# A change to a kernel

A Trainium2 kernel in Tile. Each change is traced through the code before it is run; then its result is given, and at the end why.

## The inputs

From the reference program:

~~~python
D_MODEL = 2048
BATCH = 1
SEQ = 512
DEPTH = 2
CHUNK = 64
Q_BLOCK = 128
N_A = DEPTH // 2
N_B = DEPTH - N_A
RWKV_HEAD = 64
RWKV_HEADS = D_MODEL // RWKV_HEAD
DECAY_LORA = max(32, int(round(1.8 * D_MODEL ** 0.5 / 32)) * 32)
AAA_LORA = max(32, int(round(1.8 * D_MODEL ** 0.5 / 32)) * 32)
GN_EPS = 64e-5
DIFF_HEADS = D_MODEL // 256
DIFF_HEAD_DIM = D_MODEL // DIFF_HEADS // 2
SUBLN_EPS = 1e-5
DEEPNORM_ALPHA = (2.0 * DEPTH) ** 0.25
DEEPNORM_BETA = (8.0 * DEPTH) ** -0.25
LN_EPS = 1e-5
kernel_name = "yoco_rwkv7_diffattn_deepnorm"
_drawn_inputs = setup_inputs
def setup_inputs(seed: int = 0) -> dict:
    key = jax.random.key(seed)
    ks = jax.random.split(key, 32)
    C, H, N, dh = D_MODEL, RWKV_HEADS, RWKV_HEAD, DIFF_HEAD_DIM
    f32 = jnp.float32
    nrm = lambda k, shape, s: jax.random.normal(k, shape, f32) * s
    return {
        "x": jax.random.normal(ks[0], (BATCH, SEQ, C), f32),
        "a_mu_proj": jax.random.uniform(ks[1], (N_A, 4, C), f32),
        "a_mu_lora": jax.random.uniform(ks[2], (N_A, 2, C), f32),
        "a_w_in": nrm(ks[3], (N_A, 4, C, C), C ** -0.5),
        "a_w0": jax.random.uniform(ks[4], (N_A, C), f32, -6.0, 0.0),
        "a_w1": nrm(ks[5], (N_A, C, DECAY_LORA), C ** -0.5),
        "a_w2": nrm(ks[6], (N_A, DECAY_LORA, C), 0.1 * DECAY_LORA ** -0.5),
        "a_a0": nrm(ks[7], (N_A, C), 0.5),
        "a_a1": nrm(ks[8], (N_A, C, AAA_LORA), C ** -0.5),
        "a_a2": nrm(ks[9], (N_A, AAA_LORA, C), 0.3 * AAA_LORA ** -0.5),
        "a_k_k": 0.85 + nrm(ks[10], (N_A, C), 0.05),
        "a_k_a": 1.0 + nrm(ks[11], (N_A, C), 0.05),
        "a_r_k": -0.04 + nrm(ks[12], (N_A, H, N), 0.1),
        "a_gn_g": 1.0 + nrm(ks[13], (N_A, C), 0.05),
        "a_gn_b": nrm(ks[14], (N_A, C), 0.01),
        "a_w_out": nrm(ks[15], (N_A, C, C), C ** -0.5 * DEEPNORM_BETA),
        "w_k_shared": nrm(ks[16], (C, C), C ** -0.5),
        "w_v_shared": nrm(ks[17], (C, C), C ** -0.5),
        "b_w_qg": nrm(ks[18], (N_B, C, 2 * C), C ** -0.5),
        "b_lambda": nrm(ks[19], (N_B, 4, dh), 0.1),
        "b_subln_g": 1.0 + nrm(ks[20], (N_B, 2 * dh), 0.05),
        "b_w_out": nrm(ks[21], (N_B, C, C), C ** -0.5 * DEEPNORM_BETA),
        "ln_g": 1.0 + nrm(ks[22], (DEPTH, C), 0.05),
        "ln_b": nrm(ks[23], (DEPTH, C), 0.01),
    }
def setup_inputs(seed=0):
    import zlib
    import numpy as np
    out = dict(_drawn_inputs(seed))
    spreads = {}
    factors = {'a_mu_lora': 5.817,
     'a_w1': 8.0,
     'a_w2': 8.0,
     'a_a1': 2.852,
     'a_a2': 2.835,
     'a_k_k': 7.453,
     'a_k_a': 6.206,
     'a_gn_g': 6.546,
     'a_gn_b': 25.435,
     'b_lambda': 8.0,
     'b_subln_g': 8.0,
     'ln_b': 3.693}
    for name, (base, spread) in spreads.items():
        noise = np.random.default_rng([zlib.crc32(name.encode()), seed]).standard_normal(out[name].shape)
        drawn = base * np.exp(spread * noise) if base else spread * noise
        out[name] = __import__('jax').numpy.asarray(drawn.astype(out[name].dtype))
    for name, factor in factors.items():
        out[name] = (out[name] * factor).astype(out[name].dtype)
    return out
~~~

## The kernel

This version passes the check below. Parts that the changes do not touch are left out, as marked.

~~~python
import math
from contextlib import ExitStack
import numpy as np
import concourse.bass as bass
import concourse.tile as tile
from concourse import mybir
from concourse._compat import with_exitstack
F32 = mybir.dt.float32
F32R = mybir.dt.float32r
I32 = mybir.dt.int32
AF = mybir.ActivationFunctionType
ALU = mybir.AluOpType
AX = mybir.AxisListType
PSUM = bass.MemoryType.PSUM
DRAM = bass.MemoryType.DRAM
P = 128
C = 2048
T = 512
NT = C // P
HALF = 8
L = 64
NCH = T // L
NPAIR = NT
GRP = 4
LORA = 96
K0 = math.exp(-0.5)
ALPHA = (2.0 * 2) ** 0.25
LN_EPS = 1e-5
GN_EPS = 64e-5
SUBLN_EPS = 1e-5
NH = 8
WL = 3
DH = 128
SCALE = DH ** -0.5
LAM_INIT = 0.8 - 0.6 * math.exp(-0.3 * 1)
RSQRT_SEED = float(0x5F1FFFF9)
RS_C = -0.703952253 * 0.375
C_ID, C_ONE, C_CEN, C_LE, C_LT, C_HS, C_Q, C_OB, C_SC, C_DIST = 0, 128, 256, 384, 448, 512, 514, 518, 646, 1158
N_DIST = 128 + 256 + 384 + 512
N_CONST = C_DIST + N_DIST
VECS = ["mu0", "mu1", "mu2", "mu3", "ml0", "ml1", "w0", "a0", "kk", "ka", "rk", "gg", "gb", "lg0", "lg1", "lb0", "lb1"]
def const_table():
    t = np.zeros((P, N_CONST), np.float32)
    i = np.arange(P)
    same = (i[:, None] // L == i[None, :] // L).astype(np.float32)
    t[:, C_ID:C_ID + P] = np.eye(P)
    t[:, C_ONE:C_ONE + P] = 1.0
    t[:, C_OB:C_OB + P] = same
    t[:, C_CEN:C_CEN + P] = np.eye(P) - same / L
    j = (i % L)[:, None]
    s = np.arange(L)[None, :]
    t[:, C_LE:C_LE + L] = j <= s
    t[:, C_LT:C_LT + L] = j < s
    t[:, C_HS] = i < L
    t[:, C_HS + 1] = i >= L
    t[:, C_Q:C_Q + 4] = i[:, None] // (L // 2) == np.arange(4)[None, :]
    t[:, C_SC:C_SC + T] = (np.arange(T) % L != 0)[None, :]
    o = C_DIST
    for b in range(4):
        n = (b + 1) * P
        tq = b * P + i[:, None]
        tk = np.arange(n)[None, :]
        d = np.abs(tq - tk).astype(np.float32)
        d[(tk // L) > (tq // L)] = 1e30
        t[:, o:o + n] = d
        o += n
    return t
class Fill:
    def __init__(self):
        self.t, self.jobs = 0, []
    def add(self, job, delay=0):
        self.jobs.append([self.t + delay, job])
    def tick(self):
        self.t += 1
        for j in list(self.jobs):
            if j[0] <= self.t:
                try:
                    j[0] = self.t + next(j[1])
                except StopIteration:
                    self.jobs.remove(j)
    def drain(self):
        while self.jobs:
            self.tick()
@with_exitstack
def trunk(ctx, tc, xT, wts, vecs, wa1, wa2, lamb, subg, consts, outT):
    nc = tc.nc
    V, S, G = nc.vector, nc.scalar, nc.gpsimd
    fill = Fill()
    def mm(*args, **kw):
        tc.keep_in_program_order(nc.tensor.matmul(*args, **kw))
    def transpose(*args):
        tc.keep_in_program_order(nc.tensor.transpose(*args))
    def dma(dst, src):
        tc.keep_in_program_order(nc.sync.dma_start(dst, src))
    def dma_x(dst, src):
        tc.keep_in_program_order(G.dma_start(dst, src))
    const = ctx.enter_context(tc.tile_pool(name="const", bufs=1))
    dram = ctx.enter_context(tc.tile_pool(name="dram", bufs=1, space=DRAM))
    wp = ctx.enter_context(tc.tile_pool(name="wp", bufs=2))
    xa = ctx.enter_context(tc.tile_pool(name="xa", bufs=NT))
    ps_mm = ctx.enter_context(tc.tile_pool(name="ps_mm", bufs=2, space=PSUM))
    cst = const.tile([P, C_OB], F32, name="cst")
    ident = cst[:, C_ID:C_ID + P]
    ones = cst[:, C_ONE:C_ONE + P]
    onesr = const.tile([P, P], F32R, name="onesr")
    cen = cst[:, C_CEN:C_CEN + P]
    m_le = cst[:, C_LE:C_LE + L]
    m_lt = cst[:, C_LT:C_LT + L]
    hsel = cst[:, C_HS:C_HS + 2]
    quad = cst[:, C_Q:C_Q + 4]
    vec = const.tile([P, len(VECS), NT], F32, name="vec")
    def vcol(name, m):
        k = VECS.index(name)
        return vec[:, k, m:m + 1]
    blocks = [(wts[f"in{i}"], m) for i in range(4) for m in range(NT)] + [(wts["oa"], m) for m in range(NT)]
    order = []
    for h in range(NH):
        order += [(h, kind, e) for kind in ("kvqg" if h < NH - 2 else "kvq") for e in range(2)]
    order += [(h, "g", e) for h in (NH - 2, NH - 1) for e in range(2)]
    blocks += [(wts[kind], 2 * h + e) for h, kind, e in order]
    blocks += [(wts["ob"], m) for m in range(NT)]
    paired = [i * NT for i in range(4)] + [5 * NT]
    QT = 4
    quarters = []
    for b in range(len(blocks)):
        if b in paired:
            quarters += [(b + e, q) for q in range(4) for e in range(2)]
# ... lines 128 to 132 left out
    def w_load(first=False):
        if loaded[0] < len(halves):
            b, hf = halves[loaded[0]]
            loaded[0] += 1
            w, m = blocks[b]
            raws[b, hf] = wp.tile([P, HALF, P], F32, tag="wraw", name="wraw", bufs=WL)
            if first:
                pieces.extend((raws[b, hf][:, k:k + QT], w[m, :, hf * HALF + k:hf * HALF + k + QT, :])
                              for k in range(0, HALF, QT))
            else:
                S.dma_start(raws[b, hf], w[m, :, hf * HALF:(hf + 1) * HALF, :])
    def w_split(i):
        if i < len(quarters):
            b, q = quarters[i]
            k = q % 2 * QT
            raw = raws[b, q // 2][:, k:k + QT]
            hi = wp.tile([P, QT, P], F32R, tag="whi", name="whi", bufs=3)
            lo = wp.tile([P, QT, P], F32R, tag="wlo", name="wlo", bufs=3)
            S.copy(hi, raw)
            V.tensor_sub(lo, raw, hi.bitcast(F32))
            wparts[b, q] = (hi, lo)
            if q % 2:
                w_load()
    at = [0]
    def step(ps, b, kt, xparts):
        k = kt % QT
        if k == 0:
            w_split(place[b, kt // QT] + 2)
        hi, lo = wparts[b, kt // QT]
        xh, xl = xparts[kt]
        mm(ps, lhsT=hi[:, k, :], rhs=xh, start=(kt == 0), stop=False)
        mm(ps, lhsT=hi[:, k, :], rhs=xl, start=False, stop=False)
        mm(ps, lhsT=lo[:, k, :], rhs=xh, start=False, stop=(kt == NT - 1))
    def product(xparts, after=None):
        ps = ps_mm.tile([P, T], F32, tag="mm", name="mm")
        for kt in range(NT):
            step(ps, at[0], kt, xparts)
            if after is not None:
                after(kt)
            fill.tick()
        at[0] += 1
        return ps
    def products(xparts, n, begin, end, make=None, after=None):
        first = 0
        if at[0] in paired:
            pss = [ps_mm.tile([P, T], F32, tag="mm", name="mm") for _ in range(2)]
            for e in range(2):
                begin(e)
            for kt in range(NT + 1):
                if make is not None:
                    make()
                if kt < NT:
                    step(pss[0], at[0], kt, xparts)
                    fill.tick()
                if kt == NT - 1:
                    end(0, pss[0])
                if kt:
                    step(pss[1], at[0] + 1, kt - 1, xparts)
                    fill.tick()
            end(1, pss[1])
            at[0] += 2
            first = 2
        for p in range(first, n):
            begin(p)
            end(p, product(xparts, after if p == n - 1 else None))
    def split(src, pool):
        hi = pool.tile([P, T], F32R, tag="xh", name="xh")
        lo = pool.tile([P, T], F32R, tag="xl", name="xl")
        S.copy(hi, src)
        V.tensor_sub(lo, src, hi.bitcast(F32))
        return hi, lo
    def rsqrt(src, pool, shape, tag, bufs=2, act=False):
        def t(n):
            return pool.tile(shape, F32, tag=tag + n, name="nr" + n, bufs=bufs)
        def square(dst, y, scale):
            if act:
                S.activation(dst, y, AF.Square, scale=scale)
            else:
                V.scalar_tensor_tensor(dst, y, scale * scale, y, ALU.mult, ALU.mult)
        y, u = t("y"), t("u")
        V.tensor_scalar(y.bitcast(I32), src.bitcast(I32), -0.5, RSQRT_SEED, ALU.mult, ALU.add)
        square(u, y, 1.0)
        V.tensor_mul(u, u, src)
        V.scalar_tensor_tensor(y, u, -2.38924456, y, ALU.add, ALU.mult)
        square(u, y, 0.703952253)
        V.tensor_mul(u, u, src)
        V.scalar_tensor_tensor(u, u, -10.0 / 3.0, u, ALU.add, ALU.mult)
        V.scalar_tensor_tensor(y, u, 5.0, y, ALU.add, ALU.mult)
        return y
    def x_tile(m, first=False):
        xt = (p0 if first else pm).tile([P, T + 1], F32, tag="xin", name="xin", bufs=6 if first else 3)
        (dma if first else dma_x)(xt, xT[m])
        return xt
    def mix(xt, i, m, on_pool):
        sc, mu = omu[:, i, m:m + 1], vec[:, i, m:m + 1]
        xp = xt[:, 0:T]
        t = pm.tile([P, T], F32, tag="xm", name="xm", bufs=3)
        S.mul(t, xt[:, 1:T + 1], sc)
        if on_pool:
            G.tensor_scalar(xp, xp, mu, 0.0, ALU.mult, ALU.add)
            G.tensor_add(t, t, xp)
        else:
            V.scalar_tensor_tensor(t, xp, mu, t, ALU.mult, ALU.add)
        return t
    class Mixed:
        def __init__(self, i, every=2):
            self.i, self.every, self.parts, self.x = i, every, [], []
        def make(self):
            m = len(self.parts)
            while len(self.x) < min(m + 4, NT):
                self.x.append(x_tile(len(self.x), self.i == 0))
            lo = xa.tile([P, T], F32R, tag="xl", name="xl")
            hi = xa.tile([P, T], F32R, tag="xh", name="xh")
            raw = mix(self.x[m], self.i, m, m > 1 and m % 2 == 1 if self.i == 0 else m % 3 == 2)
            S.copy(hi, raw)
            V.tensor_sub(lo, raw, hi.bitcast(F32))
            self.parts.append((hi, lo))
        def early(self, kt):
            if kt % self.every == 0:
                self.make()
        def late(self):
            if len(self.parts) < NT:
                self.make()
    def dtile(name, shape):
        return dram.tile(shape, F32, name=name)
    def dtiles(name, shape):
        return [dtile(f"{name}{p}", shape) for p in range(NPAIR)]
# ... lines 260 to 264 left out
    NSYS = GRP * 2 * NCH
    H2 = L // 2
# ... lines 267 to 271 left out
    lo_, hi_ = slice(0, L), slice(L, P)
    HEADS = ((0, lo_), (1, hi_))
    done = set()
    def until(*keys):
        while not all(k in done for k in keys):
            yield 1
    def ch(t):
        return t.rearrange("p (c t) -> p c t", t=L)
    def over(m, shape):
        return m.rearrange("p (o t) -> p o t", o=1).broadcast_to(shape)
    ctxM = ExitStack()
    pm = ctxM.enter_context(tc.tile_pool(name="pm", bufs=1))
    ctx1 = ExitStack()
    pl1 = ctx1.enter_context(tc.tile_pool(name="pl1", bufs=1))
    ps_b = [ctx1.enter_context(tc.tile_pool(name="ps_k", bufs=6, space=PSUM))]
    def big():
        return ps_b[0].tile([P, T], F32, tag="big", name="big")
    h_w, h_a = [], []
    warm = pl1.tile([P, 1], F32, name="warm")
    G.memset(warm, 0.0)
    S.activation(warm, warm, AF.Tanh)
    scm = pl1.tile([P, T], F32, name="scm")
    ctx0 = ExitStack()
    p0 = ctx0.enter_context(tc.tile_pool(name="p0", bufs=1))
    w2t = {}
    def load_w2(p):
        w2s = pl1.tile([LORA, 2, P], F32, tag="w2s", name="w2s", bufs=2)
        dma(w2s, wa2[:, :, p * P:(p + 1) * P])
        w2t[p] = w2s
    def parts(src, pool, shape, tag, bufs):
        hi = pool.tile(shape, F32R, tag=tag + "h", name="hi", bufs=bufs)
        lo = pool.tile(shape, F32R, tag=tag + "l", name="lo", bufs=bufs)
        S.copy(hi, src)
        V.tensor_sub(lo, src, hi.bitcast(F32))
        return hi, lo
    def mm3(ps, a, b, start=True, stop=True):
        mm(ps, lhsT=a[0], rhs=b[0], start=start, stop=False)
        mm(ps, lhsT=a[0], rhs=b[1], start=False, stop=False)
        mm(ps, lhsT=a[1], rhs=b[0], start=False, stop=stop)
    def low_rank():
        def load(m):
            raw = p0.tile([P, 2, 2, LORA], F32, tag="w1", name="w1r", bufs=1)
            dma(raw, wa1[:, m:m + 2])
            return raw
# ... lines 316 to 343 left out
        t = pm.tile([P, T], F32, tag="xm", name="xm", bufs=3)
# ... lines 345 to 347 left out
        done.add("lora")
    def store_r(p, rs):
        yield 3
        dma(d_r[p], rs)
        done.add(("r", p))
# ... lines 353 to 362 left out
    omu = const.tile([P, 6, NT], F32, name="omu")
    V.tensor_scalar(omu, vec[:, 0:6], -1.0, 1.0, ALU.mult, ALU.add)
    der = const.tile([P, 4, NT], F32, name="der")
# ... lines 366 to 376 left out
    onesb = pl1.tile([P, P], F32, name="onesb")
# ... lines 378 to 380 left out
    def begin_r(p):
        if p == NPAIR - 2:
            load_w2(0)
    def end_r(p, ps):
        rs = p0.tile([P, T], F32, tag="rs", name="rs", bufs=2)
        S.copy(rs, ps)
        fill.add(store_r(p, rs))
# ... lines 388 to 391 left out
    p1 = ctx1.enter_context(tc.tile_pool(name="p1", bufs=1))
    ctxI = ExitStack()
    inv = ctxI.enter_context(tc.tile_pool(name="inv", bufs=1, side="right"))
    bda = inv.tile([P, 4, P], F32, name="bda")
    bdx2 = inv.tile([P, 4, P], F32, name="bdx2")
    bd1 = [p1.tile([P, NCH, P], F32, name=f"bd1{i}") for i in range(2)]
    for t_ in bd1:
        G.memset(t_, 0.0)
    def t1(name, bufs=1):
        return p1.tile([P, T], F32, tag=name, name=name, bufs=bufs)
    pre = {}
    def decay(p):
# ... lines 404 to 409 left out
        pw = big()
        mm3(pw, (w2h[:, 0], w2l[:, 0]), h_w)
        sg = t1("sg")
        S.activation(sg, pw, AF.Tanh, scale=0.5, bias=der[:, 0, p:p + 1])
# ... lines 414 to 416 left out
        gx = p1.tile([P, NCH, L + 1], F32, tag="gx", name="gx", bufs=2)
# ... lines 418 to 420 left out
        S.activation(gi, cs, AF.Exp, scale=K0)
# ... lines 422 to 425 left out
        S.activation(ta, pa, AF.Tanh, scale=0.5, bias=der[:, 1, p:p + 1])
        kp = t1("kp", 2)
        S.activation(kp, ta, AF.Identity, scale=der[:, 2, p:p + 1], bias=der[:, 3, p:p + 1])
        AR = p1.tile([P, 2, T], F32, tag="AR1", name="AR1", bufs=2)
        V.tensor_mul(ch(AR[:, 1]), ch(rt), gx[:, :, 1:L + 1])
        kz = p1.tile([P, 2 * T + NCH], F32, tag="kz", name="kz", bufs=2)
        V.tensor_copy(kz[:, 2 * T:], gx[:, :, L:L + 1].rearrange("p c o -> p (c o)"))
        pre[p] = (rt, gx, gi, ta, kp, AR, kz)
    def phase1(p, ks):
# ... lines 435 to 438 left out
        S.activation(sq, ks, AF.Square, scale=vcol("kk", p))
        V.tensor_mul(kp, ks, kp)
        yield 2
        pn = big()
        for b in range(4):
            mm(pn[:, 2 * b:2 * b + 2], lhsT=sq[:, b * P:(b + 1) * P], rhs=hsel, start=True, stop=True)
        nv = p1.tile([P, 8], F32, tag="nv", name="nv", bufs=2)
        rb = p1.tile([P, 8, L], F32, tag="rb", name="rb")
        with tc.high_priority():
            V.tensor_scalar_max(nv, pn[:, 0:8], 1e-24)
            rn = rsqrt(nv, p1, [P, 8], "n8")
            S.mul(rb, rn.rearrange("p (b o) -> p b o", o=1).broadcast_to([P, 8, L]), RS_C)
        V.scalar_tensor_tensor(rt, rt, vcol("rk", p), kp, ALU.mult, ALU.mult)
        rkh = p1.tile([P, T], F32R, tag="kkn", name="rkh")
        rkl = p1.tile([P, T], F32R, tag="sq", name="rkl")
        S.copy(rkh, rt)
        V.tensor_sub(rkl, rt, rkh.bitcast(F32))
        yield 7 if p < NPAIR - 2 else 10
        po = big()
        mm(po, lhsT=onesr, rhs=rkh, start=True, stop=False)
        mm(po, lhsT=onesr, rhs=rkl, start=False, stop=True)
        S.copy(kz[:, T:2 * T], po)
        bd = bd1[p % 2]
# ... lines 462 to 468 left out
        for h, r in HEADS:
            V.scalar_tensor_tensor(bd[r, :, h * L:(h + 1) * L], ch(kk[r]), 0.5, ch(gi[r]), ALU.mult, ALU.mult)
        done.add(("kk", p))
        yield 7 if p < NPAIR - 2 else 10
        V.tensor_mul(kz[:, 0:T], kp, gi)
        dma(d_ar[p], AR)
        yield 1
        ab = p1.tile([P, 2, NCH, L], F32, tag="ab", name="ab", bufs=2)
# ... lines 477 to 496 left out
    NS = 4
    def solve(g):
        yield from until(("p1", g * GRP + GRP - 1))
        yield 6
        z = inv.tile([P, H2, H2], F32, tag="z", name="z")
        at_ = inv.tile([P, H2, H2], F32, tag="at", name="at")
# ... lines 503 to 507 left out
        for j in range(H2 - 1):
            n = j + 1
            ni = H2 - 1 - j
            tm = inv.tile([P, 256], F32, tag="tm", name="tm")
# ... lines 512 to 516 left out
        zt = inv.tile([P, H2, H2], F32, tag="at", name="zt")
# ... lines 518 to 523 left out
    def join(g):
        yield from until(("inv", g))
        yield 6
        def sets(ap):
            return ap.rearrange("(e s) j t -> (s j) e t", s=4)
        def diagonal(dst, src):
            G.tensor_tensor(dst.rearrange("p e (s t) -> p e s t", t=H2),
                            src.rearrange("p e (o t) -> p e o t", o=1).broadcast_to([P, NS, 4, H2]),
                            quad.rearrange("p (a s b) -> p a s b", a=1, b=1).broadcast_to([P, NS, 4, H2]), ALU.mult)
        def small(name):
            return inv.tile([P, NS, H2], F32, tag=name, name=name)
        for pl in range(GRP):
            sy = slice(pl * 16, pl * 16 + 16)
            a21, x2t, x1r = small("wv"), small("xv"), small("x1r")
            dma(a21, sets(d_au[g][sy, :, H2:L]))
            dma(x1r, sets(d_xu[g][sy]))
            dma(x2t, sets(d_xt[g][sy]))
            yield 4
            diagonal(bda, a21)
            diagonal(bdx2, x2t)
            yield 4
            pw = big()
            for e in range(NS):
                mm(pw[:, e * H2:(e + 1) * H2], lhsT=bda[:, e, :], rhs=x1r[:, e, :], start=True, stop=True)
            wv = small("wv")
            S.copy(wv, pw[:, 0:NS * H2].rearrange("p (e c) -> p e c", c=H2))
            yield 2
            px = big()
            for e in range(NS):
                mm(px[:, e * H2:(e + 1) * H2], lhsT=bdx2[:, e, :], rhs=wv[:, e, :], start=True, stop=True)
            xv = small("xv")
            S.mul(xv, px[:, 0:NS * H2].rearrange("p (e c) -> p e c", c=H2), -1.0)
            yield 3
            dma(sets(d_xl[g][sy, :, 0:H2]), xv)
            done.add(("x", g * GRP + pl))
        done.add(("solve", g))
    def each_group(f):
        for g in range(NPAIR // GRP):
            yield from f(g)
# ... lines 563 to 565 left out
    def begin_k(p):
        fill.add(decay(p), (8, 16, 9)[p] if p < 3 else 0)
    def end_k(p, ps):
        ks = t1("ks", 2)
        S.copy(ks, ps)
        fill.add(phase1(p, ks))
# ... lines 572 to 574 left out
    fixed, vts, lds, sts = {}, {}, {}, {}
    def open_p2():
        nonlocal p2, ps_u, ps_y
        ctx1.close()
        p2 = ctx2.enter_context(tc.tile_pool(name="p2", bufs=2, reuse_waits="tile"))
        ps_b[0] = ctx2.enter_context(tc.tile_pool(name="ps_b", bufs=3, space=PSUM))
        ps_u = ctx2.enter_context(tc.tile_pool(name="ps_u", bufs=2, space=PSUM))
        ps_y = ctx2.enter_context(tc.tile_pool(name="ps_y", bufs=1, space=PSUM))
        for nm in ("K", "X"):
            fixed[nm] = p2.tile([P, NCH, P], F32, name=f"bd{nm}", bufs=1)
            G.memset(fixed[nm], 0.0)
        for i in range(2):
            fixed[i] = p2.tile([P, 2, NCH, P], F32, name=f"qs{i}", bufs=1)
            G.memset(fixed[i], 0.0)
    ps_u = ps_y = None
    def load_b(p):
        yield from until(("p1", p))
        B = p2.tile([P, NCH, P], F32, tag="B", name="B", bufs=1)
        dma(B, d_be[p])
        lds[p] = [B]
    def load_k(p):
        for h, r in HEADS:
            dma(fixed["K"][r, :, (1 - h) * L:(2 - h) * L], ch(d_kz[p][r, 0:T]))
        yield 0
    def load_ar(p):
        AR = p2.tile([P, 2, T], F32, tag="AR", name="AR", bufs=1)
        dma(AR, d_ar[p])
        lds[p].append(AR)
        done.add(("ar", p))
        yield 0
    def load_x(p):
        yield from until(("x", p))
        X = fixed["X"]
        g, pl = p // GRP, p % GRP
        R = sts[p]["R"]
        bz = p2.tile([P, T], F32, tag="bz", name="bz", bufs=1)
        gls = p2.tile([P, NCH], F32, tag="gls", name="gls", bufs=3)
# ... lines 612 to 621 left out
    def start_loads(p, delay=0):
        for f in (load_b, load_ar, load_k):
            fill.add(f(p), delay)
    def phase2(p):
# ... lines 626 to 628 left out
        (B, AR), vt = lds.pop(p), vts.pop(p)
        R = p2.tile([P, NCH, 2, L], F32, tag="R", name="R", bufs=1)
        st = sts[p] = dict(R=R)
        fill.add(load_x(p), 2)
        K, X, Q = fixed["K"], fixed["X"], fixed[p % 2]
        LAR = p2.tile([P, 2, 2, NCH, L], F32, tag="LAR", name="LAR")
        W = p2.tile([P, 2, NCH, 2, L], F32, tag="W", name="W")
# ... lines 636 to 666 left out
        pt = big()
# ... lines 668 to 701 left out
        bv = p2.tile([P, T], F32, tag="bv", name="bv")
# ... lines 703 to 706 left out
    def phases2():
        yield 8
        for p in range(NPAIR):
            yield from phase2(p)
    def chains():
        for p in range(NPAIR):
            yield from until(("p2", p))
            yield from chain(p)
            fill.add(post(p), 1)
    def chain(p):
        st = sts[p]
        W, LAR, Q, gls = st["W"], st["LAR"], st["Q"], st["gls"]
        py = ps_y.tile([P, T], F32, tag="y", name="y")
        for c in range(NCH):
            pu = ps_u.tile([P, T], F32, tag="u", name="u")
# ... lines 722 to 728 left out
            if c + 1 < NCH:
                nl = p2.tile([P, L], F32, tag="nl", name="nl")
# ... lines 731 to 733 left out
            if c + 1 < NCH:
                pm_ = ps_u.tile([P, T], F32, tag="u", name="u")
# ... lines 736 to 744 left out
        ys = p2.tile([P, T], F32, tag="ys", name="ys", bufs=1)
        S.copy(ys, py)
        st["ys"] = ys
        y2 = p2.tile([P, T], F32, tag="y2", name="y2", bufs=1)
# ... lines 749 to 751 left out
    def post(p):
# ... lines 753 to 755 left out
        hi = p2.tile([P, T], F32R, tag="ngy", name="hi", bufs=1)
        lo = p2.tile([P, T], F32R, tag="ngu", name="lo", bufs=1)
# ... lines 758 to 761 left out
        mm(pv, lhsT=onesr, rhs=hi, start=True, stop=False)
        mm(pv, lhsT=onesr, rhs=lo, start=False, stop=True)
        V.tensor_scalar(y2, pv, 1.0 / L, GN_EPS, ALU.mult, ALU.add)
        rs = rsqrt(y2, p2, [P, T], "ng", 1, True)
# ... lines 766 to 768 left out
        dma(d_y[p], bv)
        done.add(("y", p))
    xg = Mixed(3)
    def begin_v(p):
        if p == 2:
            while ("p1", NPAIR - 1) not in done:
                fill.tick()
            open_p2()
            start_loads(0)
            fill.add(phases2())
            fill.add(chains())
    def end_v(p, ps):
        vts[p] = pm.tile([P, T], F32, tag="vt", name="vt", bufs=3)
        S.copy(vts[p], ps)
        done.add(("v", p))
# ... lines 784 to 788 left out
    pg = ctxG.enter_context(tc.tile_pool(name="pg", bufs=2, side="right", reuse_waits="tile"))
    xb = None
    ths, oparts = {}, []
    def gates():
        for p in range(NPAIR):
            yield from until("xb", ("th", p))
            th = ths.pop(p)
            y = pg.tile([P, T], F32, tag="yl", name="yl")
# ... lines 797 to 799 left out
            hi = xb.tile([P, T], F32R, tag="xh", name="xh")
            lo = xb.tile([P, T], F32R, tag="xl", name="xl")
# ... lines 802 to 806 left out
    GL = 4
    def begin_g(p):
        nonlocal xb
        if p == GL:
            while ("y", NPAIR - 1) not in done:
                fill.tick()
            ctx2.close()
            ctxM.close()
            xb = ctx.enter_context(tc.tile_pool(name="xb", bufs=NT, reuse_waits="tile"))
            done.add("xb")
    def end_g(p, ps):
        th = pg.tile([P, T], F32, tag="th", name="th", bufs=GL + 1)
        S.activation(th, ps, AF.Tanh, scale=0.5)
        V.scalar_tensor_tensor(th, th, 1.0, ps, ALU.add, ALU.mult)
        ths[p] = th
        done.add(("th", p))
# ... lines 823 to 825 left out
    class Norm:
        def __init__(self, pool, psum):
            self.pool, self.psum, self.z, self.d_sb = pool, psum, [], None
        def t(self, tag, bufs=1):
            return self.pool.tile([P, T], F32, tag=tag, name=tag, bufs=bufs)
        def add(self, zt, m):
            if m == 0:
                pss = self.psum.tile([P, T], F32, tag="st", name="st")
                mm(pss, lhsT=ones, rhs=zt, start=True, stop=True)
                self.s = self.t("lns")
                S.mul(self.s, pss, 1.0 / P)
                V.tensor_sub(zt, zt, self.s)
                self.a1, self.a2 = zt, self.t("lna2")
                S.activation(self.a2, zt, AF.Square)
            elif m < NT - 1:
                q = self.t("lnq", 2)
                S.activation(q, zt, AF.Square)
                if m == 1:
                    a1 = self.t("lna1")
                    G.tensor_add(a1, self.a1, zt)
                    self.a1 = a1
                else:
                    G.tensor_add(self.a1, self.a1, zt)
                V.tensor_add(self.a2, self.a2, q)
            self.z.append(zt)
            if m == NT - 2:
                fill.add(self.sums(), 9)
        def c(self, n):
            return self.pool.tile([P, 4], F32, tag="lc" + n, name="lc" + n, bufs=1)
        def sums(self):
            pt = self.token_sums(self.a1, self.a2)
            self.mean, self.var = self.c("m"), self.c("v")
            V.tensor_scalar_mul(self.mean, pt[:, 0:4], 1.0 / C)
            V.tensor_scalar(self.var, pt[:, 4:8], 1.0 / C, LN_EPS, ALU.mult, ALU.add)
            yield 0
        def token_sums(self, *srcs):
            pt = self.psum.tile([P, T], F32, tag="st", name="st")
            for i, src in enumerate(srcs):
                for b in range(4):
                    mm(pt[:, i * 4 + b:i * 4 + b + 1], lhsT=src[:, b * P:(b + 1) * P], rhs=ones[:, 0:1],
                       start=True, stop=True)
            return pt
        def finish(self):
            last = self.z[-1]
            sq = self.t("lnq", 2)
            S.activation(sq, last, AF.Square)
            pt = self.token_sums(last, sq)
            mean, var, sq4 = self.mean, self.var, self.c("s")
            V.scalar_tensor_tensor(mean, pt[:, 0:4], 1.0 / C, mean, ALU.mult, ALU.add)
            V.scalar_tensor_tensor(var, pt[:, 4:8], 1.0 / C, var, ALU.mult, ALU.add)
            V.tensor_mul(sq4, mean, mean)
            V.tensor_sub(var, var, sq4)
            q = rsqrt(var, self.pool, [P, 4], "nl", 1)
            V.scalar_tensor_tensor(mean, mean, RS_C, q, ALU.mult, ALU.mult)
            out = []
            for i, src in enumerate((mean, q)):
                wide = self.t(f"lw{i}")
                v3 = wide.rearrange("p (b t) -> p b t", t=P)
                b3 = src.rearrange("p (b o) -> p b o", o=1).broadcast_to([P, 4, P])
                if i == 0:
                    S.copy(v3, b3)
                else:
                    V.tensor_scalar_mul(v3, b3, RS_C)
                po = self.psum.tile([P, T], F32, tag=f"so{i}", name="so", bufs=1)
                for b in range(4):
                    transpose(po[:, b * P:(b + 1) * P], wide[:, b * P:(b + 1) * P], ident)
                out.append(po)
            self.d, self.q = out
        def scaled(self, out, m, pin=True):
            i = V.tensor_mul(out, self.z[m], self.q)
            if pin:
                tc.keep_in_program_order(i)
        def offset(self, bias, ngain):
            e = self.t("lne", 4)
            S.activation(e, self.d, AF.Identity, scale=ngain, bias=bias)
            return e
        def finished(self, out, bias, gain, e):
            if e is not None:
                tc.keep_in_program_order(V.scalar_tensor_tensor(out, out, gain, e, ALU.mult, ALU.add))
            else:
                if self.d_sb is None:
                    self.d_sb = self.t("lnd")
                    S.copy(self.d_sb, self.d)
                G.tensor_sub(out, out, self.d_sb)
                S.activation(out, out, AF.Identity, scale=gain, bias=bias)
    ctxL = ExitStack()
    pl_ = ctxL.enter_context(tc.tile_pool(name="pl", bufs=2, reuse_waits="tile"))
    ps_l = ctxL.enter_context(tc.tile_pool(name="ps_l", bufs=2, space=PSUM))
    ln = Norm(pl_, ps_l)
    lt = const.tile([P, 4], F32, name="lt")
    dma(lt, lamb)
    sgt = const.tile([P, 2], F32, name="sgt")
    dma(sgt, subg)
    nlam = const.tile([P, 1], F32, name="nlam")
    def lam():
        V.tensor_scalar_mul(sgt, sgt, 0.5 * (1.0 - LAM_INIT) * RS_C)
        lp = const.tile([P, 2], F32, name="lp")
        V.tensor_mul(lp[:, 0:1], lt[:, 0:1], lt[:, 1:2])
        V.tensor_mul(lp[:, 1:2], lt[:, 2:3], lt[:, 3:4])
        yield 8
        plm = ps_l.tile([P, T], F32, tag="st", name="st")
        mm(plm[:, 0:2], lhsT=ones, rhs=lp, start=True, stop=True)
        S.activation(lp, plm[:, 0:2], AF.Exp)
        V.tensor_sub(nlam, lp[:, 1:2], lp[:, 0:1])
        V.tensor_scalar_add(nlam, nlam, -LAM_INIT)
    fill.add(lam(), 32)
    ngain = const.tile([P, 2, NT], F32, name="ngain")
    k = VECS.index("lg0")
    V.tensor_scalar_mul(ngain, vec[:, k:k + 2], -1.0)
    def resid1(m):
        xt = pl_.tile([P, T], F32, tag="xin", name="xin", bufs=3)
        dma_x(xt, xT[m][:, 1:T + 1])
        yield 6
        if m:
            S.mul(xt, xt, ALPHA)
            G.tensor_sub(xt, xt, ln.s)
        res[m] = xt
    res = {}
    def end_oa(m, ps):
        zf = xa.tile([P, T], F32, tag="xl", name="zt")
        if m == 0:
            V.scalar_tensor_tensor(zf, res[m], ALPHA, ps, ALU.mult, ALU.add)
        else:
            V.tensor_add(zf, res[m], ps)
        ln.add(zf, m)
# ... lines 951 to 953 left out
    for m in range(NT + 3):
        if m < NT:
            ts.append(pl_.tile([P, T], F32, tag="x1t", name="x1t", bufs=6))
# ... lines 957 to 962 left out
    ctxB = ExitStack()
    pb = ctxB.enter_context(tc.tile_pool(name="pb", bufs=2, reuse_waits="tile"))
    ps_s = ctxB.enter_context(tc.tile_pool(name="ps_s", bufs=2, space=PSUM))
    ps_t = ctxB.enter_context(tc.tile_pool(name="ps_t", bufs=2, space=PSUM))
    ps_o = ctxB.enter_context(tc.tile_pool(name="ps_o", bufs=2, space=PSUM))
    dist = pb.tile([P, N_DIST], F32, name="dist", bufs=1)
    dma(dist, consts[:, C_DIST:C_DIST + N_DIST])
    heads = {}
    oparts2 = []
    def attention(h):
        hd = heads[h]
        bias = dist
        ratio = 2.0 ** (-8.0 / NH)
        G.tensor_scalar_mul(bias, dist, -ratio if h == 0 else ratio)
        osb = pb.tile([P, 4, 2 * DH], F32, tag="osb", name="osb", bufs=2)
        ssq = pb.tile([P, 4], F32, tag="ssq", name="ssq")
        vtm = pb.tile([P, 4, 2, P], F32, tag="vtm", name="vtm", bufs=1)
        yield 2
        for e in range(2):
            pt = ps_t.tile([P, T], F32, tag="t", name="t")
            for b in range(4):
                transpose(pt[:, b * P:(b + 1) * P], hd["v"][e][:, b * P:(b + 1) * P], ident)
            S.copy(vtm[:, :, e, :], pt.rearrange("p (b t) -> p b t", t=P))
            yield 1
        done.add(("vtm", h))
        def block(b, off):
            n = (b + 1) * P
            pj, zj = [], []
            for j in range(2):
                pss = ps_s.tile([P, T], F32, tag="s", name="s")
                mm(pss[:, :n], lhsT=hd["q"][j][:, b * P:(b + 1) * P], rhs=hd["k"][j][:, :n], start=True, stop=True)
                sc = pb.tile([P, T], F32, tag=f"sc{j}", name="sc")
                V.scalar_tensor_tensor(sc[:, :n], pss[:, :n], SCALE, bias[:, off:off + n], ALU.mult, ALU.add)
                mx = pb.tile([P, 1], F32, tag="mx", name="mx")
                V.tensor_reduce(mx, sc[:, :n], axis=AX.X, op=ALU.max, negate=True)
                zz = pb.tile([P, 1], F32, tag=f"zz{j}", name="zz")
                S.activation(sc[:, :n], sc[:, :n], AF.Exp, bias=mx, accum_out=zz)
                V.reciprocal(zz, zz)
                pj.append(sc)
                zj.append(zz)
                yield 2
            V.tensor_mul(zj[1], zj[1], nlam)
            V.tensor_scalar_mul(pj[1][:, :n], pj[1][:, :n], zj[1])
            V.scalar_tensor_tensor(pj[0][:, :n], pj[0][:, :n], zj[0], pj[1][:, :n], ALU.mult, ALU.add)
            yield 8
            pt = ps_t.tile([P, T], F32, tag="t", name="t")
            for e in range(b + 1):
                transpose(pt[:, e * P:(e + 1) * P], pj[0][:, e * P:(e + 1) * P], ident)
            at_ = pb.tile([P, T], F32, tag="at", name="at", bufs=1)
            S.copy(at_[:, :n], pt[:, :n])
            yield 3
            po = ps_o.tile([P, T], F32, tag="o", name="o")
            for e in range(b + 1):
                mm(po[:, 0:2 * DH], lhsT=at_[:, e * P:(e + 1) * P], rhs=vtm[:, e].rearrange("p a d -> p (a d)"),
                   start=(e == 0), stop=(e == b))
            S.copy(osb[:, b, :], po[:, 0:2 * DH])
            S.activation(pj[1][:, 0:2 * DH], po[:, 0:2 * DH], AF.Square, accum_out=ssq[:, b:b + 1])
            done.add(("blk", h, b))
        off = 0
        for b in range(4):
            fill.add(block(b, off))
            off += (b + 1) * P
# ... lines 1025 to 1032 left out
        for e in range(2):
            pt = ps_o.tile([P, T], F32, tag="o", name="o")
# ... lines 1035 to 1041 left out
    def end_b(i, ps):
        h, kind, e = order[i]
        hd = heads.setdefault(h, {"k": [], "v": [], "q": [], "gt": []})
        if kind == "g":
            th = pb.tile([P, T], F32, tag=f"gt{e}", name="gt", bufs=1)
# ... lines 1047 to 1049 left out
            if e == 1:
                done.add(("g", h))
        else:
            t = pb.tile([P, T], F32, tag=f"{kind}{e}", name=f"t{kind}", bufs=2 if kind != "v" else 1)
            S.copy(t, ps)
            hd[kind].append(t)
            if kind == "q" and e == 1:
                fill.add(attention(h))
    products(x1, len(order), lambda i: None, end_b)
    fill.drain()
    ctxB.close()
    pl_ = ctx.enter_context(tc.tile_pool(name="pl2", bufs=2, reuse_waits="tile"))
    ps_l = ctx.enter_context(tc.tile_pool(name="ps_l2", bufs=2, space=PSUM))
    ln = Norm(pl_, ps_l)
    res = {}
    def resid2(m):
        xh, xl = x1[m]
        r = pl_.tile([P, T], F32, tag="rs", name="rs", bufs=3)
        yield 6
        if m:
            V.scalar_tensor_tensor(r, xl.bitcast(F32), ALPHA, ln.s, ALU.mult, ALU.subtract)
        else:
            V.tensor_scalar_mul(r, xl.bitcast(F32), ALPHA)
        V.scalar_tensor_tensor(r, xh.bitcast(F32), ALPHA, r, ALU.mult, ALU.add)
        res[m] = r
    def end_ob(m, ps):
        zt = xa.tile([P, T], F32, tag="xl", name="zt")
        V.tensor_add(zt, res[m], ps)
        ln.add(zt, m)
    products(oparts2, NT, lambda m: fill.add(resid2(m), 2), end_ob)
    ln.finish()
    for m in range(NT):
        zt = ln.z[m]
# ... lines 1083 to 1088 left out
    def wt(w):
        return np.ascontiguousarray(w.reshape(NT, P, NT, P).transpose(2, 1, 0, 3))
    def cols(v):
        return v.reshape(NT, P).T
# ... lines 1093 to 1113 left out
def _build(tc, ap, outT):
    wts = {k[2:]: v for k, v in ap.items() if k.startswith("w_")}
    trunk(tc, ap["xT"], wts, ap["vecs"], ap["wa1"], ap["wa2"], ap["lamb"], ap["subg"], ap["consts"], outT)
def kernel(**inputs):
# ... lines 1118 to 1121 left out
    ap = {k: nc.dram_tensor(f"in_{k}", v.shape, mybir.dt.from_np(v.dtype), kind="ExternalInput").ap()
          for k, v in arrs.items()}
    outT = nc.dram_tensor("outT", (NT, P, T), F32, kind="ExternalOutput").ap()
# ... lines 1125 to 1130 left out
~~~

## The check

Each version is built for the chip and then run in the instruction-level simulator with its race detector on. The run must end, and the outputs must be finite and agree with the reference within bounds. A version can fail by a data race, a semaphore race, a deadlock, NaN or inf, wrong values, a read of memory that it has not written, or a refusal by the build. The simulator fills memory that was never written with NaN and refuses most reads of bytes that still belong to an earlier tile. Tile gives a tile its slot at its first write; tiles of one tag take their slots in the order in which the code first writes them, while other ready work may be reordered; a deadlock over slots is found when the kernel is built.

## Change 1, to the kernel above

~~~diff
--- before.py
+++ after.py
@@ -36,7 +36,7 @@
 RSQRT_SEED = float(0x5F1FFFF9)
 RS_C = -0.703952253 * 0.375
 C_ID, C_ONE, C_CEN, C_LE, C_LT, C_HS, C_Q, C_OB, C_SC, C_DIST = 0, 128, 256, 384, 448, 512, 514, 518, 646, 1158
-N_DIST = 128 + 256 + 384 + 512
+N_DIST = T
 N_CONST = C_DIST + N_DIST
 VECS = ["mu0", "mu1", "mu2", "mu3", "ml0", "ml1", "w0", "a0", "kk", "ka", "rk", "gg", "gb", "lg0", "lg1", "lb0", "lb1"]
 def const_table():
@@ -55,15 +55,9 @@
     t[:, C_HS + 1] = i >= L
     t[:, C_Q:C_Q + 4] = i[:, None] // (L // 2) == np.arange(4)[None, :]
     t[:, C_SC:C_SC + T] = (np.arange(T) % L != 0)[None, :]
-    o = C_DIST
-    for b in range(4):
-        n = (b + 1) * P
-        tq = b * P + i[:, None]
-        tk = np.arange(n)[None, :]
-        d = np.abs(tq - tk).astype(np.float32)
-        d[(tk // L) > (tq // L)] = 1e30
-        t[:, o:o + n] = d
-        o += n
+    d = (T - P + i)[:, None] - np.arange(T)[None, :]
+    far = np.arange(T)[None, :] // L > (T - P + i)[:, None] // L
+    t[:, C_DIST:] = np.where(far, 1e30, np.abs(d))
     return t
 class Fill:
     def __init__(self):
@@ -115,7 +109,7 @@
     blocks = [(wts[f"in{i}"], m) for i in range(4) for m in range(NT)] + [(wts["oa"], m) for m in range(NT)]
     order = []
     for h in range(NH):
-        order += [(h, kind, e) for kind in ("kvqg" if h < NH - 2 else "kvq") for e in range(2)]
+        order += [(h, kind, e) for kind in ("vkqg" if h < NH - 2 else "vkq") for e in range(2)]
     order += [(h, "g", e) for h in (NH - 2, NH - 1) for e in range(2)]
     blocks += [(wts[kind], 2 * h + e) for h, kind, e in order]
     blocks += [(wts["ob"], m) for m in range(NT)]
@@ -243,7 +237,7 @@
                 self.x.append(x_tile(len(self.x), self.i == 0))
             lo = xa.tile([P, T], F32R, tag="xl", name="xl")
             hi = xa.tile([P, T], F32R, tag="xh", name="xh")
-            raw = mix(self.x[m], self.i, m, m > 1 and m % 2 == 1 if self.i == 0 else m % 3 == 2)
+            raw = mix(self.x[m], self.i, m, (m > 1 and m % 2, m % 3 == 2, m % 3 > 0, True)[self.i])
             S.copy(hi, raw)
             V.tensor_sub(lo, raw, hi.bitcast(F32))
             self.parts.append((hi, lo))
@@ -444,16 +438,15 @@
             mm(pn[:, 2 * b:2 * b + 2], lhsT=sq[:, b * P:(b + 1) * P], rhs=hsel, start=True, stop=True)
         nv = p1.tile([P, 8], F32, tag="nv", name="nv", bufs=2)
         rb = p1.tile([P, 8, L], F32, tag="rb", name="rb")
-        with tc.high_priority():
-            V.tensor_scalar_max(nv, pn[:, 0:8], 1e-24)
-            rn = rsqrt(nv, p1, [P, 8], "n8")
-            S.mul(rb, rn.rearrange("p (b o) -> p b o", o=1).broadcast_to([P, 8, L]), RS_C)
+        V.tensor_scalar_max(nv, pn[:, 0:8], 1e-24)
+        rn = rsqrt(nv, p1, [P, 8], "n8")
+        S.mul(rb, rn.rearrange("p (b o) -> p b o", o=1).broadcast_to([P, 8, L]), RS_C)
         V.scalar_tensor_tensor(rt, rt, vcol("rk", p), kp, ALU.mult, ALU.mult)
         rkh = p1.tile([P, T], F32R, tag="kkn", name="rkh")
         rkl = p1.tile([P, T], F32R, tag="sq", name="rkl")
         S.copy(rkh, rt)
         V.tensor_sub(rkl, rt, rkh.bitcast(F32))
-        yield 7 if p < NPAIR - 2 else 10
+        yield 9
         po = big()
         mm(po, lhsT=onesr, rhs=rkh, start=True, stop=False)
         mm(po, lhsT=onesr, rhs=rkl, start=False, stop=True)
@@ -469,7 +462,7 @@
         for h, r in HEADS:
             V.scalar_tensor_tensor(bd[r, :, h * L:(h + 1) * L], ch(kk[r]), 0.5, ch(gi[r]), ALU.mult, ALU.mult)
         done.add(("kk", p))
-        yield 7 if p < NPAIR - 2 else 10
+        yield 7
         V.tensor_mul(kz[:, 0:T], kp, gi)
         dma(d_ar[p], AR)
         yield 1
@@ -768,15 +761,15 @@
         yield 10
         dma(d_y[p], bv)
         done.add(("y", p))
-    xg = Mixed(3)
+    xg = Mixed(3, 3)
     def begin_v(p):
         if p == 2:
             while ("p1", NPAIR - 1) not in done:
                 fill.tick()
             open_p2()
             start_loads(0)
+            fill.add(chains())
             fill.add(phases2())
-            fill.add(chains())
     def end_v(p, ps):
         vts[p] = pm.tile([P, T], F32, tag="vt", name="vt", bufs=3)
         S.copy(vts[p], ps)
@@ -974,23 +967,27 @@
         bias = dist
         ratio = 2.0 ** (-8.0 / NH)
         G.tensor_scalar_mul(bias, dist, -ratio if h == 0 else ratio)
-        osb = pb.tile([P, 4, 2 * DH], F32, tag="osb", name="osb", bufs=2)
+        osb = pb.tile([P, 4, 2 * DH], F32, tag="osb", name="osb", bufs=1)
         ssq = pb.tile([P, 4], F32, tag="ssq", name="ssq")
-        vtm = pb.tile([P, 4, 2, P], F32, tag="vtm", name="vtm", bufs=1)
+        vtm = [pb.tile([P, 4, 2, P], F32R, tag="vt" + n, name="vt" + n, bufs=1) for n in "hl"]
         yield 2
         for e in range(2):
             pt = ps_t.tile([P, T], F32, tag="t", name="t")
             for b in range(4):
                 transpose(pt[:, b * P:(b + 1) * P], hd["v"][e][:, b * P:(b + 1) * P], ident)
-            S.copy(vtm[:, :, e, :], pt.rearrange("p (b t) -> p b t", t=P))
+            ptv = pt.rearrange("p (b t) -> p b t", t=P)
+            S.copy(vtm[0][:, :, e, :], ptv)
+            V.tensor_sub(vtm[1][:, :, e, :], ptv, vtm[0][:, :, e, :].bitcast(F32))
             yield 1
         done.add(("vtm", h))
-        def block(b, off):
+        def block(b):
             n = (b + 1) * P
+            nw = max(n, 2 * P)
+            off = T - n
             pj, zj = [], []
             for j in range(2):
                 pss = ps_s.tile([P, T], F32, tag="s", name="s")
-                mm(pss[:, :n], lhsT=hd["q"][j][:, b * P:(b + 1) * P], rhs=hd["k"][j][:, :n], start=True, stop=True)
+                mm3(pss[:, :nw], [t[:, b * P:(b + 1) * P] for t in hd["q"][j]], [t[:, :nw] for t in hd["k"][j]])
                 sc = pb.tile([P, T], F32, tag=f"sc{j}", name="sc")
                 V.scalar_tensor_tensor(sc[:, :n], pss[:, :n], SCALE, bias[:, off:off + n], ALU.mult, ALU.add)
                 mx = pb.tile([P, 1], F32, tag="mx", name="mx")
@@ -1008,20 +1005,19 @@
             pt = ps_t.tile([P, T], F32, tag="t", name="t")
             for e in range(b + 1):
                 transpose(pt[:, e * P:(e + 1) * P], pj[0][:, e * P:(e + 1) * P], ident)
-            at_ = pb.tile([P, T], F32, tag="at", name="at", bufs=1)
-            S.copy(at_[:, :n], pt[:, :n])
+            at_ = [pb.tile([P, T], F32R, tag="at" + n_, name="at" + n_, bufs=1) for n_ in "hl"]
+            S.copy(at_[0][:, :n], pt[:, :n])
+            V.tensor_sub(at_[1][:, :n], pt[:, :n], at_[0][:, :n].bitcast(F32))
             yield 3
             po = ps_o.tile([P, T], F32, tag="o", name="o")
             for e in range(b + 1):
-                mm(po[:, 0:2 * DH], lhsT=at_[:, e * P:(e + 1) * P], rhs=vtm[:, e].rearrange("p a d -> p (a d)"),
-                   start=(e == 0), stop=(e == b))
+                mm3(po[:, 0:2 * DH], [t[:, e * P:(e + 1) * P] for t in at_],
+                    [t[:, e].rearrange("p a d -> p (a d)") for t in vtm], e == 0, e == b)
             S.copy(osb[:, b, :], po[:, 0:2 * DH])
             S.activation(pj[1][:, 0:2 * DH], po[:, 0:2 * DH], AF.Square, accum_out=ssq[:, b:b + 1])
             done.add(("blk", h, b))
-        off = 0
         for b in range(4):
-            fill.add(block(b, off))
-            off += (b + 1) * P
+            fill.add(block(b))
             yield 8
         yield from until(*[("blk", h, b) for b in range(4)])
         V.tensor_scalar(ssq, ssq, 1.0 / (2 * DH), SUBLN_EPS, ALU.mult, ALU.add)
@@ -1050,8 +1046,11 @@
             if e == 1:
                 done.add(("g", h))
         else:
-            t = pb.tile([P, T], F32, tag=f"{kind}{e}", name=f"t{kind}", bufs=2 if kind != "v" else 1)
-            S.copy(t, ps)
+            if kind == "v":
+                t = pb.tile([P, T], F32, tag=f"v{e}", name="tv", bufs=1)
+                S.copy(t, ps)
+            else:
+                t = parts(ps, pb, [P, T], f"{kind}{e}", 1)
             hd[kind].append(t)
             if kind == "q" and e == 1:
                 fill.add(attention(h))
~~~

### Trace

1. The diff in order.
   - The distance table shrinks from four blocks (1280 columns) to one of 512.
   - `order` becomes v, k, q per head, with g after q for heads 0 to 5.
   - `mix` chooses the Pool by a tuple over `i`.
   - `phase1` loses `high_priority`, and its yields become 9 and 7.
   - `Mixed(3, 3)` spaces the early makes by three.
   - `chains()` is added before `phases2()`.
   - `osb` goes from two slots to one.
   - `vtm` and `at_` become F32R pairs (`vth`, `vtl`, `ath`, `atl`).
   - Scores and values use `mm3`, with `nw = max(n, 2 * P)` and `off = T - n`.
   - k and q become pairs through `parts(..., 1)`, one slot each.

2. Does the single table give every block its distances? For b=0, off=384, and column tk holds 384+i-(384+tk) = i-tk. For b=3, off=0 and the value is 384+i-tk. For b=1, off=256 gives 128+i-tk. The shifts are multiples of 64, so the chunk mask shifts equally. `t[:, C_DIST:]` is 512 wide, as is the DMA into `dist`. The values agree.

3. Does `nw` read unwritten bytes? For b=0, nw=256. `parts` writes all 512 columns of k, so `t[:, :nw]` is written. The extra PSUM columns 128..255 are never read by `pss[:, :n]`. Each score group fits one bank.

4. Are the `mm3` flags right? For scores, start is on the first matmul and stop on the third. For `po` with b=2, only e=0 starts and only e=2 stops, with nine matmuls into one 256-column range. The Trainium skill's PSUM page says only the first matmul should clear the bits. Here it does, and the matmuls are pinned.

5. New operands. `V.tensor_sub(vtm[1]..., ptv, ...)` and the same form for `at_` have one PSUM input and one SBUF input, which VectorE may take. The F32R tiles are written by `S.copy` and a subtraction before any matmul. The transposes still take F32 `hd["v"]` and `pj[0]`.

6. Space in `pb`, per partition: k and q stay at eight 2 KiB tiles; `vtm` +4 KiB, `at_` +2, `osb` -4, `dist` -3. The net is -1 KiB, so the pool shrinks.

7. Is weight order intact? The paired position 5*NT now holds v0 and v1 of head 0, both of kind v. `blocks` and `end_b` use the same `order`, so the weights match the tiles.

8. Do one-slot k and q survive? `attention(h)` is added when q1 of head h ends. Counted in ticks from there, scores run at about 6 to 32. The next k0 ends at tick 80 with g present, and at tick 48 for head 7 after head 6. Both are later. The next v0 ends at tick 16 at the earliest, while the v transposes run at ticks 3 and 4. These slots turn over.

9. `Mixed(3, 3)`: the early makes at kt 0, 3, ..., 15 produce six parts, and `late` makes one more before each step. At paired trip kt there are at least min(16, 7+kt) parts, so `xparts[kt]` exists. Part j replaces a tile used at kt=j, no later than 3j. The all-Pool mixing for i=3 reads x tiles behind a pinned DMA, but its arithmetic is not pinned and is ready first, as at m=2 with `m % 3 == 2`.

10. `phase1` now reaches the `kz` product at tick 18 instead of 16. `rkl` (tag `sq`) is read at tick 11, before the next `sq` at 16. `kp` has two slots and its late reader on VectorE is not pinned. The lines of `decay` and `phase1` that fix the other tags are partly left out. Swapping `chains` and `phases2` moves a chain by at most a tick behind `until(("p2", p))`; the slot lines there are left out as well.

11. Does one slot of `osb` suffice? For heads 0 to 5, g follows q at once: g ends at tick 32, and the next head's first `osb` write comes after 128 ticks. Heads 6 and 7 differ: the order is q6, v7, k7, q7, g6, g6, g7, g7.

12. Count from the end of q7. `attention(7)` starts at tick 1, its v transposes are at 3 and 4, and block 0 is added at 5 and runs at 6. Its scores are at 6 and 8, the combine at 10, the transposes at 18, and `po` with `S.copy(osb[:, b, :], ...)` at 21. Block 1 does the same at 29 and block 2 at 37. `done.add(("g", 6))` comes with the end of the second g6 product, at tick 32.

13. Suspicion: are the reads of head 6's `osb` traced after tick 32? The tail of `attention` allocates `pt = ps_o.tile([P, T], F32, tag="o", ...)` per e, and the `("g", h)` key is set for a consumer. The line that waits for it is left out, so its place relative to the `osb` transposes is not shown.

14. If the wait stands before that loop, the consequence follows. Head 7's `osb` needs the only slot, held by head 6 until its transposes. `po` of blocks 0 and 1 take both `o` slots at ticks 21 and 29, and their copies wait for `osb`. Head 6's `pt` at about tick 33 needs an `o` slot. The pinned matmuls keep that order, so the cycle is `osb`, `po`, `pt`, `osb`. With two `osb` slots the copies of head 7 proceed and the cycle does not exist. If the transposes precede the wait, one slot is enough.

15. Weighing: the table, operands, accumulation flags, k/q slots and space all close on printed lines. The exposed place is the single `osb` slot across heads 6 and 7, whose gates are deferred. The printed schedule puts head 7's writes before head 6's gates are ready, so a slot deadlock found at build is the forecast. It is held moderately, because the gate wait is unseen.

Verdict before the run: it deadlocks (chance of passing: 42 in 100).

### Result

The version deadlocked.

~~~text
DeadlockException: Deadlock detected!
Tile osb_19935 (needed by I-20103, InstTensorCopy from kernel.py::1016) is waiting for a slot of tag 'osb' (without tag= or offset=, a tile's tag is its name) of pool 'pb' (bufs=1); all of that tag's slots are held by osb_19295.
Tile sc_20129 (needed by I-20130, InstTensorScalarPtr from kernel.py::992) is waiting for a slot of tag 'sc1' of pool 'pb' (bufs=2); all of that tag's slots are held by sc_19995, sc_20054.
Tile wraw_20266 (needed by I-20267, InstDMACopy from kernel.py::137) is waiting for a slot of tag 'wraw' (without tag= or offset=, a tile's tag is its name) of pool 'wp' (bufs=3); all of that tag's slots are held by wraw_20025, wraw_20094, wraw_20166.
Tile whi_20262 (needed by I-20264, InstTensorCopy from kernel.py::145) is waiting for a slot of tag 'whi' (without tag= or offset=, a tile's tag is its name) of pool 'wp' (bufs=3); all of that tag's slots are held by whi_20136, whi_20162, whi_20215.
Tile o_20222 (needed by I-20223, InstMatmult from kernel.py::86) is waiting for a slot of tag 'o' (without tag= or offset=, a tile's tag is its name) of pool 'ps_o' (bufs=2); all of that tag's slots are held by o_20099, o_20171.
If the tiles on a line above must be live at the same time, raise bufs= for their tag or give some of them another tag.
  line 1124, in kernel: with tile.TileContext(nc, schedule_with_timeline_sim=True) as tc:
~~~

## Trying a fix

Step 14 found it: `osb_19935`, written at line 1016, awaits `osb_19295`; `o_20222`, a transpose's tile at line 86, awaits `o_20099` and `o_20171`. Head 6 must release `osb` before head 7's blocks. Ordering g6 before v7 supplies that; a second slot costs 4 KiB.

~~~diff
--- before.py
+++ after.py
@@ -110,6 +110,5 @@
     order = []
     for h in range(NH):
-        order += [(h, kind, e) for kind in ("vkqg" if h < NH - 2 else "vkq") for e in range(2)]
-    order += [(h, "g", e) for h in (NH - 2, NH - 1) for e in range(2)]
+        order += [(h, kind, e) for kind in "vkqg" for e in range(2)]
     blocks += [(wts[kind], 2 * h + e) for h, kind, e in order]
     blocks += [(wts["ob"], m) for m in range(NT)]
~~~

Head 6 now takes the order of heads 0 to 5: its gate ends 32 ticks after q6, and head 7's first `osb` write falls about 149 ticks after q6. Head 7 has no successor, and `fill.drain()` finishes it. Weights follow, since `blocks` and `end_b` share `order`; the allocation of `pb` stays unchanged. The remaining risk is a later fault, in the closing products or in left-out lines, which the deadlock hid. Chance of passing: 85 in 100.

The patched version passed the check.

The run confirms that order alone frees the slot: g6 now ends before head 7's attention begins, with `osb` still at one slot. The patch cures the fault and keeps the change's v-first order. It gives up the gate deferral of heads 6 and 7, so g6's products no longer overlap head 7's attention. With one slot, head 6 need release `osb` only before the first `osb` copy of head 7's block 0, not before all the work of those blocks; the new order gives more than that. The try's placing of head 6's tail after its gate leans on a left-out line; the patched version was not run on a chip.

## Why change 1 failed

The rule is from the check's description and the message: a tile's first write waits until a slot of its tag is free, and the slot is freed only after the old tile's last use. Before the change, heads 6 and 7 deferred their gates too, but `osb` had two slots, so head 7's copies could proceed and hand back their `o` slots.

On a chip. The build stops while the instructions are being ordered, so no program exists and nothing reaches a chip.

The trace in hindsight. The forecast was right. Steps 11 to 14 decided it.

Step 10 is false for the last two pairs: "tick 18 instead of 16" holds for p < NPAIR - 2; for p = 14 and 15 the old yields give 2+10+10 = 22. Its "the next `sq` at 16" also does not follow for the first two k products: in the paired loop of `products` they end two ticks apart, so what spaces their `sq` tiles is in left-out lines.

Steps 13 and 14 rested on the left-out gate wait; the message settles the order that matters: `o_20222`, first written by one of head 6's transposes, finds both slots held by `o_20099` and `o_20171`, the `po` tiles of head 7's blocks 0 and 1. The wait itself stays on a left-out line. The doubts in step 10 about left-out `phase1` and `chain` lines are not named by the message. The patched version keeps those hunks and passed the check, so they did not fail there, though no run tested them alone.

To carry over. When a tag loses slots, find the last use of the tile that must free the slot, here head 6's transposes, and check whether work that waits for the new tile holds something that this last use needs: a slot of another tag in any pool, here `o`, or an earlier place in a pinned order.
